# A change to a kernel

A Trainium2 kernel in Tile. Each change is traced through the code before it is run; then its result is given, and at the end why.

## The inputs

From the reference program:

~~~python
D_MODEL = 1024
BATCH = 1
SEQ = 512
DEPTH = 1
HEAD_DIM = 64
N_HEADS_MOBA = 8
N_HEADS_SB = 8
WIDTH_MOBA = N_HEADS_MOBA * HEAD_DIM
WIDTH_SB = N_HEADS_SB * HEAD_DIM
MOBA_BLOCK = 256
MOBA_TOPK = 3
MOBA_Q_CHUNK = 16
SB_Q_BLOCK = 128
REL_BUCKETS = 32
REL_MAX_DIST = 128
NORM_EPS = 1e-6
NEG_INF = -1e30
PROJ_SPLITS = [WIDTH_MOBA] * 4 + [WIDTH_SB] * 4 + [D_MODEL] * 2
IN_WIDTH = sum(PROJ_SPLITS)
SPLIT_POINTS = [int(c) for c in np.cumsum(PROJ_SPLITS)[:-1]]
kernel_name = "hybrid_moba_stickbreaking_block"
_drawn_inputs = setup_inputs
def setup_inputs(seed: int = 0) -> dict:
    key = jax.random.key(seed)
    ks = jax.random.split(key, 10)
    f32 = jnp.float32
    x = jax.random.normal(ks[0], (BATCH, SEQ, D_MODEL), f32)
    norm_w = 1.0 + 0.02 * jax.random.normal(ks[1], (DEPTH, D_MODEL), f32)
    w_in = jax.random.normal(ks[2], (DEPTH, D_MODEL, IN_WIDTH), f32) * D_MODEL ** -0.5
    merge_gate_b = 0.01 * jax.random.normal(ks[3], (DEPTH, 2 * D_MODEL), f32)
    q_norm_w = 1.0 + 0.02 * jax.random.normal(ks[4], (DEPTH, HEAD_DIM), f32)
    k_norm_w = 1.0 + 0.02 * jax.random.normal(ks[5], (DEPTH, HEAD_DIM), f32)
    rel_bias = 0.2 * jax.random.normal(ks[6], (N_HEADS_MOBA, REL_BUCKETS), f32)
    w_up_moba = jax.random.normal(ks[7], (DEPTH, WIDTH_MOBA, D_MODEL), f32) * WIDTH_MOBA ** -0.5
    w_up_sb = jax.random.normal(ks[8], (DEPTH, WIDTH_SB, D_MODEL), f32) * WIDTH_SB ** -0.5
    w_out = jax.random.normal(ks[9], (DEPTH, D_MODEL, D_MODEL), f32) * D_MODEL ** -0.5
    return {"x": x, "norm_w": norm_w, "w_in": w_in, "merge_gate_b": merge_gate_b,
            "q_norm_w": q_norm_w, "k_norm_w": k_norm_w, "rel_bias": rel_bias,
            "w_up_moba": w_up_moba, "w_up_sb": w_up_sb, "w_out": w_out}
def setup_inputs(seed=0):
    import zlib
    import numpy as np
    out = dict(_drawn_inputs(seed))
    spreads = {}
    factors = {'norm_w': 7.659,
     'merge_gate_b': 42.633,
     'q_norm_w': 8.0,
     'k_norm_w': 8.0,
     'rel_bias': 6.823}
    for name, (base, spread) in spreads.items():
        noise = np.random.default_rng([zlib.crc32(name.encode()), seed]).standard_normal(out[name].shape)
        drawn = base * np.exp(spread * noise) if base else spread * noise
        out[name] = __import__('jax').numpy.asarray(drawn.astype(out[name].dtype))
    for name, factor in factors.items():
        out[name] = (out[name] * factor).astype(out[name].dtype)
    return out
~~~

## The kernel

This version passes the check below.

~~~python
from contextlib import ExitStack, nullcontext
import numpy as np
import concourse.bass as bass
import concourse.tile as tile
from concourse import mybir
from concourse._compat import with_exitstack
F32 = mybir.dt.float32
F32R = mybir.dt.float32r
BF16 = mybir.dt.bfloat16
AF = mybir.ActivationFunctionType
ALU = mybir.AluOpType
AX = mybir.AxisListType
P = 128
S = 512
HS = S // 2
D = 1024
KT = D // P
NT = S // P
H = 8
HD = 64
BUCKETS = 32
MAX_DIST = 128
EPS = 1e-6
BIG = 1e30
TW = S + P
SM = 32
WARM = 9
AT = {3: 6, 2: 3, 1: 0, 0: 2}
PQ = 10 * 32
TERMS = {"T1": ("11", "12"), "T2": ("22", "T1"), "T3": ("22", "12"), "T4": ("21", "T2")}
BLOCKS = [b + h for b in ("11", "21", "12", "22") for h in "ab"]
OUT = [b + h for b in ("11", "21", "T2", "T1", "T3", "22", "T4") for h in "ab"]
SUMS = {(4, 1): ("T1a",), (5, 1): ("T1b",), (6, 1): ("T2a",)}
Y_SUMS = {0: ("T2b",), 2: ("T3a", "T3b"), 5: ("T4a", "T4b")}
FRONT = ("g:0", "g:1", "g:2", "g:3", "g:4", "g:5", "g:6")
FILLS = ("q:0", "k:0", "za:0", "",
         "za:1", "q:1", "g:7", "",
         "k:1", "za:2", "g:8", "",
         "q:2", "za:3", "g:9", "",
         "k:2", "q:3", "zb:0", "g:10",
         "zb:1", "k:3", "up:0", "g:11",
         "zb:2", "g:12", "up:1", "g:13",
         "zb:3", "g:14", "up:2", "up:3",
         "g:15")
@with_exitstack
def hybrid_layer(ctx: ExitStack, tc: tile.TileContext, x, xT, w, rel, out):
    nc = tc.nc
    V, A, G, T = nc.vector, nc.scalar, nc.gpsimd, nc.tensor
    PSUM = bass.MemoryType.PSUM
    cp = ctx.enter_context(tc.tile_pool(name="cp", bufs=1))
    wp = ctx.enter_context(tc.tile_pool(name="wp", bufs=3))
    xp = ctx.enter_context(tc.tile_pool(name="xp", bufs=8))
    vp = ctx.enter_context(tc.tile_pool(name="vp", bufs=8))
    gp = ctx.enter_context(tc.tile_pool(name="gp", bufs=30))
    tp = ctx.enter_context(tc.tile_pool(name="tp", bufs=4))
    dp = ctx.enter_context(tc.tile_pool(name="dp", bufs=1, space=bass.MemoryType.DRAM))
    pp = ctx.enter_context(tc.tile_pool(name="pp", bufs=2, space=PSUM))
    BANKS = {"pj": 2, "s": 6}
    def bank(tag, name):
        return pp.tile([P, S], F32, tag=tag, bufs=BANKS[tag], name=name)
    def slot(name, dt=F32):
        return gp.tile([P, S], dt, tag="g", name=name)
    x0 = cp.tile([P, SM + S], F32, name="x0")
    raw0 = wp.tile([P, 1024], F32, tag="wr", bufs=3, name="wr0")
    nc.sync.dma_start(x0[:, :SM + P], xT[:, :SM + P])
    nc.scalar.dma_start(raw0[:, :S], w[0][:, :S])
    warm = tp.tile([P, P], BF16, tag="sx", bufs=2, name="warm")
    V.memset(warm, 0.0)
    half = cp.tile([P, NT], F32, name="half")
    G.memset(half, -0.5)
    spare = cp.tile([P, NT], F32, name="spare")
    A.activation(spare, half, AF.Copy)
    e_dr = dp.tile([H, TW], F32, name="e_dr")
    rb = cp.tile([H, BUCKETS], F32, name="rb")
    sm = x0[:, :SM]
    nw, mb, qw, kw = sm[:, 0:8], sm[:, 8:24], sm[:, 24:25], sm[:, 25:26]
    ahead, low, sums = [], {}, {}
    turn_of = cp.tile([1, 1], F32, name="turn_of")
    WO = w.shape[0] - len(BLOCKS)
    WV, VOUT = 8, [("v", b + h) for b in ("11", "22", "T2", "21", "T3", "T1", "T4") for h in "ab"]
    stream = list(range(WV)) + list(range(16, 16 + len(FRONT))) + VOUT + list(range(16 + len(FRONT), WO)) + OUT
    def block(name, base):
        return w[base + BLOCKS.index(name)]
    def load_v(name, part, after):
        t = vp.tile([P, H // 2, 2, P], F32, tag="v", name=f"v{name}{part}").rearrange("p a b d -> p (a b d)")
        sums["v", name + part] = t
        with tc.issue_after(after):
            return nc.gpsimd.dma_start(t, block(TERMS[name][0] + part, WV)).ins
    def add_v(name, part, after):
        if name == "T4":
            sums["v", "T4" + part] = sums["v", "T2" + part]
        two = TERMS[name][1] if name != "T4" else "21"
        src = sums["v", two + part] if two[0] == "T" else block(two + part, WV)
        with tc.issue_after(after):
            return nc.gpsimd.dma_start(sums["v", name + part], src, accum_op=ALU.add).ins
    def each(step, names, after):
        for name in names:
            for half in "ab":
                after = step(name, half, after)
        return after
    def sum_w(names, done):
        with tc.issue_after(G.tensor_copy(turn_of, done[:1, :1].bitcast(F32)).ins):
            for n in range(2):
                for name in names:
                    if n == 0:
                        sums[name] = vp.tile([P, H // 2, 2, P], F32, tag="v", name=name).rearrange("p a b d -> p (a b d)")
                    blk = TERMS[name[:2]][n]
                    src = sums[blk + name[2]] if blk[0] == "T" else w[WO + BLOCKS.index(blk + name[2])]
                    nc.gpsimd.dma_start(sums[name], src, **({"accum_op": ALU.add} if n else {}))
    count = [0]
    def load_w():
        while len(ahead) < 3 and count[0] < len(stream):
            ahead.append(fetch_w(count[0]))
            count[0] += 1
        return ahead.pop(0)
    def fetch_w(c):
        cuts = ((0, 512), (512, 1024)) if c < 2 else ((0, 1024),)
        item = stream[c]
        if item in sums:
            raw = sums[item]
        else:
            src = w[item] if isinstance(item, int) else block(item[1], WV) if item[0] == "v" else block(item, WO)
            raw = wp.tile([P, 1024], F32, tag="wr", bufs=3, name=f"wr{c}") if c else raw0
            for a, b in cuts:
                if a == 0 and 0 < c < 4:
                    raw_x(2 * c)
                if a or c:
                    nc.sync.dma_start(raw[:, a:b], src[:, a:b])
                if a == 0 and c < 4:
                    for k in (0, 1) if c == 0 else (2 * c + 1,):
                        raw_x(k)
        hi = wp.tile([P, 1024], F32R, tag="wh", name=f"wh{c}")
        lo = wp.tile([P, 1024], F32R, tag="wl", name=f"wl{c}")
        if c == 0:
            low[c] = load_x(0)
        for a, b in cuts:
            A.activation(hi[:, a:b], raw[:, a:b], AF.Copy)
            with tc.issue_after(low[0]) if c == 0 else nullcontext():
                low[c] = V.tensor_tensor(lo[:, a:b], raw[:, a:b], hi[:, a:b].bitcast(F32), op=ALU.subtract).ins
        return hi, lo
    xH, xL = [], []
    xraw = {}
    def raw_x(k):
        if k == 0:
            xraw[k] = x0[:, SM:]
            nc.sync.dma_start(x0[:, SM + P:], xT[:, SM + P:SM + S])
        else:
            xraw[k] = slot(f"xr{k}")
            nc.sync.dma_start(xraw[k], xT[:, SM + k * S:SM + (k + 1) * S])
        if k == 4:
            nc.sync.dma_start(rb, rel)
    def load_x(k):
        raw = xraw[k]
        h = xp.tile([P, S], F32R, tag="xh", name=f"xh{k}")
        l = xp.tile([P, S], F32R, tag="xl", name=f"xl{k}")
        if k == 0:
            for cs in (slice(0, P), slice(P, S)):
                V.tensor_scalar(h[:, cs], raw[:, cs], nw[:, k:k + 1], None, op0=ALU.mult)
        else:
            A.activation(h, raw, AF.Copy, scale=nw[:, k:k + 1])
        last = V.scalar_tensor_tensor(l, raw, nw[:, k:k + 1], h.bitcast(F32), op0=ALU.mult, op1=ALU.subtract)
        xH.append(h)
        xL.append(l)
        return last.ins
    pw = bank("pj", "pwarm")
    for i in range(WARM):
        T.matmul(pw.rearrange("p (i t) -> p i t", t=P), warm, warm.unsqueeze(1).to_broadcast([P, NT, P]),
                 start=True, stop=True)
    GROUPS = (("s", "s", "s", "s"), ("s", "s", "pj", "pj"))
    end, guard = [None], [None]
    def mm3(ps, aH, aL, bH, bL, start, stop, on=False):
        with tc.issue_after(guard[0]) if guard[0] and start else nullcontext():
            T.matmul(ps, aH, bL, start=start, stop=False, skip_group_check=on)
        T.matmul(ps, aL, bH, start=False, stop=False, skip_group_check=on)
        end[0] = T.matmul(ps, aH, bH, start=False, stop=stop, skip_group_check=on).ins
    def section_tc(group, name, first=False, hooks=None):
        ps = [bank(GROUPS[group][t], f"{name}{t}") for t in range(NT)]
        for c in range(4):
            hi, lo = load_w()
            if first:
                for k in (2 * c, 2 * c + 1)[c == 0:]:
                    load_x(k)
            if first and c == 0:
                opening(ps, hi, lo)
            for kk, t in steps(c) if not first or c else ():
                k = 2 * c + kk
                cs = slice(kk * S, (kk + 1) * S)
                ts = slice(t * P, (t + 1) * P)
                mm3(ps[t], xH[k][:, ts], xL[k][:, ts], hi[:, cs], lo[:, cs], k == 0, k == KT - 1)
            if hooks and c in hooks:
                hooks[c]()
        return ps
    def section_k(hooks):
        psr = bank("pj", "psR")
        ps = [bank(GROUPS[1][t], f"ka{t}") for t in range(NT)]
        w_of = [load_w()]
        for c in range(4):
            tiles = ((0, range(3)), (1, range(3)), (0, (3,)), (1, (3,))) if c == 0 else ((c, range(NT)),) if c > 1 else ()
            for n, (cc, ts_of) in enumerate(tiles):
                if cc == len(w_of):
                    w_of.append(load_w())
                hi, lo = w_of[cc]
                for at, (kk, t) in enumerate([(kk, t) for t in ts_of for kk in range(2)] if cc == 3 else
                                             [(kk, t) for kk in range(2) for t in ts_of]):
                    k = 2 * cc + kk
                    cs, ts = slice(kk * S, (kk + 1) * S), slice(t * P, (t + 1) * P)
                    mm3(ps[t], xH[k][:, ts], xL[k][:, ts], hi[:, cs], lo[:, cs], k == 0, k == KT - 1)
                    if c == 0 and n == 1 and at == 0:
                        spread_rows(psr)
            hooks[c]()
        return ps
    def opening(ps, hi, lo):
        for k in range(2):
            for n, (x, y) in enumerate(((xH, hi), (xL, hi), (xH, lo))):
                for t in range(NT):
                    T.matmul(ps[t], x[k][:, t * P:(t + 1) * P], y[:, k * S:(k + 1) * S],
                             start=(k == 0 and n == 0), stop=False)
    def steps(c, n=NT):
        if c == 3:
            return [(kk, i) for i in range(n) for kk in range(2)]
        return [(kk, i) for kk in range(2) for i in range(n)]
    last = {}
    ss = cp.tile([P, 2, NT], F32, name="ss")
    r = cp.tile([P, NT], F32, name="r")
    ms = cp.tile([P, NT], F32, name="ms")
    ones = cp.tile([P, P], F32R, name="ones")
    spare_ones = cp.tile([P, P], F32, name="spare_ones")
    G.memset(spare_ones, 1.0)
    A.activation(ones, spare_ones, AF.Copy)
    def row_norm():
        for t in range(NT):
            for m in range(2):
                xn = slot(f"xn{t}{m}")
                nc.sync.dma_start(xn, x[t * P:(t + 1) * P, m * S:(m + 1) * S])
                A.activation(xn, xn, AF.Square, accum_out=ss[:, m, t:t + 1])
        with tc.issue_after(last["table"]):
            G.tensor_tensor(ms, ss[:, 0, :], ss[:, 1, :], op=ALU.add)
        G.tensor_scalar(ms, ms, 1.0 / D, EPS, op0=ALU.mult, op1=ALU.add)
        G.tensor_tensor(r, ms, half, op=ALU.pow)
    begin = cp.tile([P, S + P + 1], F32, name="begin")
    G.memset(begin, 0.0)
    for cs, base in ((slice(0, S), S - P - 1), (slice(S, S + P + 1), 0)):
        G.affine_select(out=begin[:, cs], in_=begin[:, cs], pattern=[[-1, cs.stop - cs.start]],
                        compare_op=ALU.not_equal, fill=1.0, base=base, channel_multiplier=1)
    short = cp.tile([P, 3, P + 1], F32, name="om_short")
    for n, value in enumerate((1.0, 0.0, 1.0)):
        G.memset(short[:, n, P:], value)
    oms = [cp.tile([P, S + 1], F32, name=f"om{i}") for i in range(2)]
    for om in oms:
        G.memset(om[:, S:], 1.0)
    e_sb = cp.tile([H, TW], F32, name="e_sb")
    G.memset(e_sb, BIG)
    def bias_table():
        for b, m, n in _t5_runs():
            last["table"] = G.tensor_scalar(e_sb[:, m:m + n], rb[:, b:b + 1].to_broadcast([H, n]), -1.0, 1.0,
                                            op0=ALU.mult, op1=ALU.mult).ins
        nc.gpsimd.dma_start(e_dr, e_sb)
    ps_qa = section_tc(0, "qa", first=True, hooks={0: bias_table, 3: row_norm})
    loaded = each(load_v, ("T1", "T2"), G.tensor_scalar(ms, ms, HD * EPS, None, op0=ALU.mult).ins)
    R = cp.tile([P, S], F32, name="R")
    rr = [cp.tile([P, NT], dt, name=f"rr{n}") for n, dt in enumerate((F32R, F32))]
    A.activation(rr[0], r, AF.Copy)
    V.tensor_tensor(rr[1], r, rr[0].bitcast(F32), op=ALU.subtract)
    diag = [slot(f"diag{n}", F32R) for n in range(2)]
    eye = begin[:, S - P - 1:S - 1]
    V.tensor_tensor(diag[0].rearrange("p (t q) -> p t q", t=NT), eye.unsqueeze(1).to_broadcast([P, NT, P]),
                    rr[0].bitcast(F32).unsqueeze(2).to_broadcast([P, NT, P]), op=ALU.mult)
    for t in range(NT):
        A.activation(diag[1][:, t * P:(t + 1) * P], eye, AF.Copy, scale=rr[1][:, t:t + 1])
    def spread_rows(ps):
        T.matmul(ps, ones, diag[1], start=True, stop=False)
        T.matmul(ps, ones, diag[0], start=False, stop=True)
        A.activation(R, ps, AF.Copy)
    def normalize(k):
        raw = xraw[k]
        V.scalar_tensor_tensor(raw, raw, nw[:, k:k + 1], R, op0=ALU.mult, op1=ALU.mult)
        A.activation(xH[k], raw, AF.Copy)
        V.tensor_tensor(xL[k], raw, xH[k].bitcast(F32), op=ALU.subtract)
    mixed = {}
    def mix_x(k):
        a, b = xraw[k], xraw[k + 4]
        left, right = slice(0, HS), slice(HS, S)
        V.tensor_tensor(b[:, right], a[:, right], b[:, right], op=ALU.subtract)
        V.tensor_tensor(a[:, right], a[:, left], a[:, right], op=ALU.subtract)
        V.tensor_tensor(a[:, left], b[:, right], a[:, left], op=ALU.subtract)
        V.tensor_tensor(b[:, left], b[:, left], a[:, left], op=ALU.add)
        h = tp.tile([P, 4 * PQ], F32R, tag="pt", bufs=4, name=f"mx{k}")
        if k < 2:
            l = tp.tile([P, 4 * PQ], F32R, tag="turned", bufs=2, name=f"ml{k}")
            l = [l[:, n * S:(n + 1) * S] for n in range(2)]
        else:
            l = [tp.tile([P, S], F32R, tag=("p3", "sx")[n], bufs=2, name=f"ml{k}{n}") for n in range(2)]
        for n, raw in enumerate((a, b)):
            hi, lo = h[:, n * S:(n + 1) * S], l[n]
            A.activation(hi, raw, AF.Copy)
            V.tensor_tensor(lo, raw, hi.bitcast(F32), op=ALU.subtract)
            for cs, name in ((left, ("S2", "S4")[n]), (right, ("S3", "S1")[n])):
                mixed[name, k] = hi[:, cs], lo[:, cs]
    def load_bias(h):
        bt = oms[h % 2][:, :S]
        nc.sync.dma_start(bt, bass.AP(tensor=e_dr.tensor, offset=e_dr.offset + h * TW, ap=[[1, P], [1, S]]))
        return bt
    def blocks(a):
        return a.rearrange("p (i t) -> p i t", t=P)
    def mirror(a):
        return blocks(a)[:, :, ::-1]
    def head_norm(ps, name, after=None, behind=None):
        st = tp.tile([P, NT, H], F32, tag="st", bufs=2, name=f"{name}st")
        for t in range(NT):
            sq = tp.tile([P, S], F32, tag="sx", bufs=2, name=f"{name}sq{t}")
            A.activation(sq, ps[t], AF.Square)
            V.reduce_sum(st[:, t, :], sq.rearrange("p (h d) -> p h d", h=H), axis=AX.X)
            with tc.issue_after(after) if after else nullcontext():
                G.tensor_scalar(st[:, t, :], st[:, t, :], ms[:, t:t + 1], None, op0=ALU.add)
            last[name] = after = G.tensor_tensor(st[:, t, :], st[:, t, :], half[:, :1].to_broadcast([P, H]),
                                                 op=ALU.pow).ins
            if behind and t in behind:
                after = behind[t](after)
        return st
    def head_rows(ps, name, st):
        rows = []
        for t in range(NT):
            n = slot(f"{name}n{t}")
            V.tensor_tensor(n.rearrange("p (h d) -> p h d", h=H), ps[t].rearrange("p (h d) -> p h d", h=H),
                            st[:, t, :].unsqueeze(2).to_broadcast([P, H, HD]), op=ALU.mult)
            rows.append(n)
        return rows
    def split(ps, name, scale):
        hi, lo = slot(f"{name}h", F32R), slot(f"{name}l", F32R)
        A.activation(hi, ps, AF.Copy, scale=scale)
        V.scalar_tensor_tensor(lo, ps, scale, hi.bitcast(F32), op0=ALU.mult, op1=ALU.subtract)
        return hi, lo
    def flip(rows, name):
        dr = dp.tile([S, S], F32, name=f"{name}dr")
        for half in range(2):
            tr = vp.tile([P, H // 2, 2, P], F32, tag="v", name=f"{name}t{half}")
            tr = tr.rearrange("p a b d -> p (a b d)").rearrange("p (k i r) -> p k i r", k=8, i=NT)
            for i in range(NT):
                V.transpose(tr[:, :, i, :], rows[i][:, half * 256:(half + 1) * 256].rearrange("p (k c) -> p k c", k=8))
            for a in range(4):
                nc.sync.dma_start(bass.AP(tensor=dr.tensor, offset=dr.offset + half * 256 * S + a * P,
                                          ap=[[S, 32], [32 * S, 8], [1, P]]),
                                  tr[a * 32:(a + 1) * 32].rearrange("c k i r -> c k (i r)"))
        return dr
    def fetch(dr, name):
        res = []
        for p in range(H // 2):
            res.append(slot(f"{name}T{p}"))
            with tc.issue_after(summed[-1]):
                nc.gpsimd.dma_start(res[p], dr[p * P:(p + 1) * P, :])
        return res
    def by_block(a):
        return a.rearrange("p i (a r) -> p i a r", a=4)
    def split_flipped(raws, name):
        res = []
        for p, raw in enumerate(raws):
            hi, lo = slot(f"{name}{p}h", F32R), slot(f"{name}{p}l", F32R)
            src = raw.rearrange("p (a i r) -> p i a r", a=4, i=NT)
            h, l = (by_block(blocks(x)) for x in (hi, lo))
            if name == "qa":
                whole = slot(f"{name}{p}")
                A.activation(by_block(mirror(whole)), src, AF.Copy, scale=nqk)
                src, h, l = whole, hi, lo
            A.activation(h, src, AF.Copy)
            V.tensor_tensor(l, src, h.bitcast(F32), op=ALU.subtract)
            res.append((hi, lo))
        return res
    nqk = cp.tile([P, 1], F32, name="nqk")
    G.tensor_scalar(nqk, qw, -HD ** 0.5, kw, op0=ALU.mult, op1=ALU.mult)
    st, qa, ka, summed = {}, [], [], []
    def norm(ps, name, **order):
        st[name] = head_norm(ps, name, **order)
    def spread(ps, name):
        with tc.issue_after(low[count[0] - 2]):
            rows = head_rows(ps, name, st[name])
        flipped[name] = flip(rows, name)
    flipped, raws = {}, {}
    def bring(name):
        raws[name] = fetch(flipped[name], name)
    ps_ka = section_k({0: lambda: norm(ps_qa, "qa", after=loaded, behind={
                                           1: lambda after: each(add_v, ("T1",), after),
                                           3: lambda after: summed.append(each(load_v, ("T3",), each(add_v, ("T2",), after)))}),
                                       1: lambda: (normalize(0), normalize(1)),
                                       2: lambda: (normalize(2), normalize(3)),
                                       3: lambda: (normalize(4), normalize(5), normalize(6), normalize(7),
                                                   spread(ps_qa, "qa"))})
    home = ["s"]
    def chunk_ct(name):
        hi, lo = load_w()
        ps = bank(home[0], name)
        for k in range(KT):
            ks = slice(k * P, (k + 1) * P)
            mm3(ps, hi[:, ks], lo[:, ks], xH[k], xL[k], k == 0, k == KT - 1)
        return ps
    def scores(br, p, q, k, res):
        (qh, ql), (kh, kl) = q[p], k[p]
        for grp in ((3,), (2,), (1, 0)):
            ps = [bank("s", f"s{br}{2 * p + b}{grp[0]}") for b in range(2)]
            c = 0
            for i in grp:
                n = (i + 1) * P
                for m, (x, y) in enumerate(((qh, kl), (ql, kh), (qh, kh))):
                    for b in range(2):
                        o = slice(b * HD, (b + 1) * HD)
                        T.matmul(ps[b][:, c:c + n], x[o, i * P:(i + 1) * P], y[o, :n], start=m == 0, stop=m == 2)
                for b in range(2):
                    res[2 * p + b][i] = ps[b][:, c:c + n]
                c += n
            for b in range(2):
                res[2 * p + b][grp] = ps[b][:, :c]
    def row_tiles(br, h):
        p10 = tp.tile([P, 3 * P], F32, tag="p1", bufs=2, name=f"p{br}{h}1")
        return {3: tp.tile([P, S], F32, tag="p3", bufs=2, name=f"p{br}{h}3"),
                2: tp.tile([P, 3 * P], F32, tag="p2", bufs=2, name=f"p{br}{h}2"),
                1: p10[:, :2 * P], 0: p10[:, 2 * P:], (1, 0): p10}
    def softmax(h, sc, bias):
        rows = row_tiles("a", h)
        m = tp.tile([P, 3, NT], F32, tag="m", bufs=4, name=f"m{h}")
        for two in ((3, 2), (1, 0)):
            for i in two:
                n = (i + 1) * P
                V.tensor_tensor_reduce(rows[i], sc[i], bias[:, S - n:], scale=1.0, scalar=3e38, op0=ALU.add,
                                       op1=ALU.min, accum_out=m[:, 0, i:i + 1])
                A.activation(rows[i], rows[i], AF.Exp, bias=m[:, 0, i:i + 1], scale=-1.0, accum_out=m[:, 1, i:i + 1])
            V.reciprocal(m[:, 2, two[1]:two[0] + 1], m[:, 1, two[1]:two[0] + 1])
            for i in two:
                V.tensor_scalar(rows[i], rows[i], m[:, 2, i:i + 1], None, op0=ALU.mult)
        return rows
    evicted = []
    def stick(h, sc, bias):
        rows = row_tiles("b", h)
        for i in (3, 2):
            n = (i + 1) * P
            om = oms[i - 2]
            with tc.issue_after(evicted[-1]):
                A.activation(om[:, S - n:S], sc[i], AF.Sigmoid, scale=-1.0)
            A.activation(rows[i], sc[i], AF.Sigmoid)
            sx = tp.tile([P, S], F32, tag="sx", bufs=2, name=f"sx{h}{i}")
            V.tensor_tensor_scan(sx[:, n - 1::-1] if n == S else sx[:, :n][:, ::-1], om[:, S + 1 - n:][:, ::-1],
                                 begin[:, S - n:S][:, ::-1], 0.0, op0=ALU.mult, op1=ALU.add)
            V.tensor_tensor(rows[i], rows[i], sx[:, :n], op=ALU.mult)
        z, p = (a.rearrange("p (n c) -> p n c", n=3) for a in (sc[1, 0], rows[1, 0]))
        with tc.issue_after(evicted[-1]):
            A.activation(short[:, :, :P], z, AF.Sigmoid, scale=-1.0)
        A.activation(p, z, AF.Sigmoid)
        n = 3 * (P + 1) - 1
        sx = tp.tile([P, S], F32, tag="sx", bufs=2, name=f"sx{h}1")
        V.tensor_tensor_scan(sx[:, :n][:, ::-1], short.rearrange("p n c -> p (n c)")[:, 1:][:, ::-1],
                             begin[:, S + P + 1 - n:][:, ::-1], 0.0, op0=ALU.mult, op1=ALU.add)
        V.tensor_tensor(p, p, sx[:, :n + 1].rearrange("p (n c) -> p n c", n=3)[:, :, :P], op=ALU.mult)
        return rows
    def turn(br, h, rows):
        turned = tp.tile([P, 4, 10, 32], F32, tag="turned", bufs=2, name=f"turned{br}{h}")
        for i, n in ((3, 4), (2, 3), ((1, 0), 3)):
            at = AT[i if i in (3, 2) else 1]
            V.transpose(turned[:, :, at:at + n, :].rearrange("p q j r -> p j q r"),
                        rows[i].rearrange("p (j q c) -> p j q c", j=n, q=4))
        return turned
    def put(br, h, turned):
        dr = dp.tile([P, 4 * PQ], F32, tag="pd", bufs=4, name=f"pd{br}{h}")
        for a in range(4):
            nc.sync.dma_start(bass.AP(tensor=dr.tensor, offset=dr.offset + a * PQ,
                                      ap=[[4 * PQ, 32], [32 * 4 * PQ, 4], [1, PQ]]),
                              turned[a * 32:(a + 1) * 32].rearrange("c q k r -> c q (k r)"))
        return dr
    def get(br, h, dr):
        pt = tp.tile([P, 4 * PQ], F32, tag="pt", bufs=4, name=f"pt{br}{h}")
        nc.scalar.dma_start(pt, dr)
        return pt
    ocol = {}
    def weighted(tag, br, p, vv, pts):
        po = bank(tag, f"po{br}{p}")
        for j, i, n in ((3, 3, 1), (2, 2, 2), (1, 1, 3), (0, 1, 3), (0, 0, 1)):
            for b in range(2):
                o, c = slice(b * HD, (b + 1) * HD), (2 * p + b) * HD
                at = AT[i] + j
                src = pts[b].rearrange("p (a n r) -> p a n r", a=4, r=32)[:, :, at:at + 3 * (n - 1) + 1:3, :]
                with tc.issue_after(end[0]):
                    guard[0] = T.matmul(po[o, :].rearrange("p (a n r) -> p a n r", a=4, r=32)[:, :, i:i + n, :],
                                        vv[j][:, c:c + HD], src, start=j == NT - 1, stop=j == 0,
                                        skip_group_check=True).ins
        ocol[br, p] = u = slot(f"o{br}{p}")
        dst, z = (by_block((mirror if br == "a" else blocks)(x)) for x in (u, zr[br, p]))
        V.tensor_tensor(dst, po.rearrange("p (a i r) -> p a i r", a=4, i=4).rearrange("p a i r -> p i a r"), z,
                        op=ALU.mult)
    zr, qb, kb = {}, [], []
    def f_z(br, p):
        ps = chunk_ct(f"z{br}{p}")
        zr[br, p] = slot(f"z{br}{p}")
        A.activation(zr[br, p], ps, AF.Sigmoid)
        V.tensor_tensor(zr[br, p], ps, zr[br, p], op=ALU.mult)
    def f_q(p):
        qb.append(split(chunk_ct(f"qb{p}"), f"qb{p}", HD ** -0.5))
    def f_k(p):
        kb.append(split(chunk_ct(f"kb{p}"), f"kb{p}", 1.0))
    gates = {}
    def f_g(i):
        ps = chunk_ct(f"gl{i}")
        g = slot(f"gl{i}")
        evicted.append(A.activation(g, ps, AF.Sigmoid, bias=mb[:, i:i + 1]).ins)
        gates[i] = g
    for i, word in enumerate(FRONT):
        f_g(int(word.split(":")[1]))
        if i == 0:
            norm(ps_ka, "ka", after=summed[0])
            mix_x(0)
        elif i == 1:
            mix_x(1)
            summed.append(each(add_v, ("T3",), last["ka"]))
        elif i == 2:
            bring("qa")
            mix_x(2)
        elif i == 3:
            spread(ps_ka, "ka")
            mix_x(3)
        elif i == 4:
            bring("ka")
        elif i == 5:
            qa.extend(split_flipped(raws["qa"], "qa"))
    def product(ps, a, start):
        for c in range(2):
            hi, lo = load_w()
            for kk, t in ([(kk, t) for kk in range(2) for t in range(2)] if c == 0 else
                          [(kk, t) for t in range(2) for kk in range(2)]):
                k = 2 * c + kk
                ts, cs = slice(t * P, (t + 1) * P), slice(kk * S, (kk + 1) * S)
                mm3(ps[t], a[k][0][:, ts], a[k][1][:, ts], hi[:, cs], lo[:, cs], start and k == 0, k == 3, True)
    def values():
        v_of = {}
        for br in "ab":
            two = [vp.tile([P, H // 2, 2, P], F32, tag="v", name=f"v{br}s{t}").rearrange("p a b d -> p (a b d)")
                   for t in range(2)]
            v_of[br] = [two[t // 2][:, t % 2 * S:(t % 2 + 1) * S] for t in range(NT)]
        a11, a12 = ([(xH[k + d][:, :HS], xL[k + d][:, :HS]) for k in range(4)] for d in (0, 4))
        a22 = [(xH[k + 4][:, HS:], xL[k + 4][:, HS:]) for k in range(4)]
        s1, s2, s3, s4 = ([mixed[f"S{n}", k] for k in range(4)] for n in (1, 2, 3, 4))
        X, Z, Y = ([bank("s", f"v{n}{t}") for t in range(2)] for n in "xzy")
        product(X, a11, True)
        for t in range(2):
            A.activation(v_of["a"][t], X[t], AF.Copy)
        product(Y, s4, True)
        top = [slot(f"vb{t}") for t in range(2)]
        for t in range(2):
            A.activation(top[t], Y[t], AF.Copy)
        product(X, s2, False)
        for t in range(2):
            V.tensor_tensor(top[t], top[t], X[t], op=ALU.subtract)
        each(add_v, ("T4",), last["ka"])
        product(Z, a12, True)
        for t in range(2):
            V.tensor_tensor(v_of["a"][t], Z[t], v_of["a"][t], op=ALU.add)
        ka.extend(split_flipped(raws["ka"], "ka"))
        product(X, s3, False)
        low_b = [slot(f"vc{t}") for t in range(2)]
        for t in range(2):
            A.activation(low_b[t], X[t], AF.Copy)
        Y = [bank("s", f"vw{t}") for t in range(2)]
        product(Y, s1, True)
        for t in range(2):
            V.tensor_tensor(v_of["b"][2 + t], Y[t], low_b[t], op=ALU.subtract)
        for t in range(2):
            V.tensor_tensor(v_of["b"][t], Y[t], top[t], op=ALU.add)
        product(X, a22, False)
        for t in range(2):
            A.activation(v_of["a"][2 + t], X[t], AF.Copy)
        return v_of
    v_of = values()
    oH, oL = {}, {}
    def split_o(br, p):
        u = ocol[br, p]
        oH[br, p] = slot(f"oh{br}{p}", F32R)
        oL[br, p] = slot(f"ol{br}{p}", F32R)
        A.activation(oH[br, p], u, AF.Copy)
        V.tensor_tensor(oL[br, p], u, oH[br, p].bitcast(F32), op=ALU.subtract)
    yH, yL = [], []
    sH, sL, s3 = [], [], []
    def up(br, c):
        hi, lo = load_w()
        us = [bank(home[0] if br == "a" or 2 * c + u > 5 else "s", f"y{br}{2 * c + u}") for u in range(2)]
        order = [(u, p) for u in range(2) for p in range(4)]
        if br == "b" and c == 0:
            order.sort(key=lambda at: (max(at[1], 1), at))
        for u, p in order:
            ks = slice((u * 4 + p) * P, (u * 4 + p + 1) * P)
            mm3(us[u], hi[:, ks], lo[:, ks], oH[br, p], oL[br, p], p == 0, p == 3)
        for u, ps in enumerate(us):
            n = 2 * c + u
            g = gates[n if br == "a" else 8 + n]
            V.tensor_tensor(g, ps, g, op=ALU.mult)
            if br == "b":
                V.tensor_tensor(g, g, gates[n], op=ALU.add)
                split_y(n)
                if n in Y_SUMS:
                    sum_w(Y_SUMS[n], yH[n])
    def split_y(n):
        g = gates[8 + n]
        yH.append(xp.tile([P, S], F32R, tag="xh", name=f"yh{n}"))
        yL.append(xp.tile([P, S], F32R, tag="xl", name=f"yl{n}"))
        part(yH[n], yL[n], g, slice(0, HS))
    def part(hi, lo, raw, cs, at=None):
        at = at or cs
        A.activation(hi[:, at], raw[:, cs], AF.Copy)
        V.tensor_tensor(lo[:, at], raw[:, cs], hi[:, at].bitcast(F32), op=ALU.subtract)
    def sums_21(k):
        d, a, b = gates[k], gates[8 + k], gates[12 + k]
        V.tensor_tensor(d[:, :HS], a[:, :HS], a[:, HS:], op=ALU.subtract)
        V.tensor_tensor(a[:, HS:], a[:, HS:], b[:, HS:], op=ALU.subtract)
        V.tensor_tensor(a[:, :HS], a[:, HS:], a[:, :HS], op=ALU.subtract)
        sH.append(slot(f"sh{k}", F32R))
        sL.append(slot(f"sl{k}", F32R))
        part(sH[k], sL[k], a, slice(0, S))
    def sum_4(k):
        a, b = gates[8 + k], gates[12 + k]
        V.tensor_tensor(b[:, :HS], b[:, :HS], a[:, :HS], op=ALU.add)
        part(yH[k], yL[k], b, slice(0, HS), slice(HS, S))
    def split_3(k):
        t = slot(f"s3{k}", F32R)
        s3.append((t[:, :HS], t[:, HS:]))
        part(*s3[k], gates[k], slice(0, HS))
    make = {"za": lambda i: f_z("a", i), "zb": lambda i: f_z("b", i), "q": f_q, "k": f_k, "g": f_g,
            "up": lambda i: up("a", i)}
    fills = [[(kind, int(i)) for kind, i in (word.split(":") for word in part.split())] for part in FILLS]
    def fill(tag="pj"):
        home[0] = tag
        for kind, i in fills.pop(0):
            make[kind](i)
    PAIRS = [("a", p) for p in range(H // 2)] + [("b", p) for p in range(H // 2)]
    done = {}
    def head(m, b):
        return PAIRS[m][0], 2 * PAIRS[m][1] + b
    def finish(m, tag="s"):
        br, p = PAIRS[m]
        weighted(tag, br, p, v_of[br], [done.pop((m, b)) for b in range(2)])
        split_o(br, p)
    for m, (br, p) in enumerate(PAIRS):
        q, k = (qa, ka) if br == "a" else (qb, kb)
        sc = {h: {} for h in (2 * p, 2 * p + 1)}
        with tc.issue_after(end[0]):
            scores(br, p, q, k, sc)
        if m > 1:
            finish(m - 2, "pj")
        for b in range(2):
            h = 2 * p + b
            bias = load_bias(h) if br == "a" else None
            done[m, b] = put(br, h, turn(br, h, (softmax if br == "a" else stick)(h, sc[h], bias)))
            fill()
            if not b:
                done[m, 0] = get(*head(m, 0), done[m, 0])
        for b in range(2):
            if not b:
                done[m, 1] = get(*head(m, 1), done[m, 1])
            if (m, b) in SUMS:
                sum_w(SUMS[m, b], done[m, b])
            fill("pj" if (b or not fills[1]) and m < 7 else "s")
    fill()
    for m in (6, 7):
        finish(m)
    assert not fills
    for c in range(4):
        up("b", c)
    left, right = slice(0, HS), slice(HS, S)
    A11 = [(yH[k][:, left], yL[k][:, left]) for k in range(4)]
    A12 = [(yH[k + 4][:, left], yL[k + 4][:, left]) for k in range(4)]
    A22 = [(yH[k + 4][:, right], yL[k + 4][:, right]) for k in range(4)]
    S4 = [(yH[k][:, right], yL[k][:, right]) for k in range(4)]
    def rows_of(r, c, t):
        return slice((2 * r + t) * P, (2 * r + t + 1) * P), slice(c * S, (c + 1) * S)
    def residual(r, c):
        res = []
        for t in range(2):
            res.append(slot(f"xres{r}{c}{t}"))
            nc.sync.dma_start(res[t], x[rows_of(r, c, t)])
        return res
    def store(res, r, c, late=True):
        for t in range(2):
            ts, ms = rows_of(r, c, t)
            if late:
                nc.gpsimd.dma_start(res[t], x[ts, ms], accum_op=ALU.add)
            nc.sync.dma_start(out[ts, ms], res[t])
    def take(ps, name):
        res = [slot(f"{name}{t}") for t in range(2)]
        for t in range(2):
            A.activation(res[t], ps[t], AF.Copy)
        return res
    def add(res, a, b, op=ALU.add):
        for t in range(2):
            V.tensor_tensor(res[t], a[t], b[t], op=op)
    X, Z = ([bank("s", f"{n}{t}") for t in range(2)] for n in ("ox", "oz"))
    product(X, A11, True)
    for k in range(4):
        sums_21(k)
        if k == 1:
            r11 = take(X, "r11")
    S1 = [(sH[k][:, right], sL[k][:, right]) for k in range(4)]
    S2 = [(sH[k][:, left], sL[k][:, left]) for k in range(4)]
    product(Z, A12, True)
    add(r11, Z, r11)
    store(r11, 0, 0)
    r12 = residual(0, 1)
    product(X, S2, False)
    for k in range(4):
        split_3(k)
    add(r12, r12, X, ALU.subtract)
    Y = [bank("s", f"oy{t}") for t in range(2)]
    product(Y, S1, True)
    r22 = take(Y, "r22")
    for k in range(4):
        sum_4(k)
    product(X, s3, False)
    for k in range(4, KT):
        part(yH[k], yL[k], gates[8 + k], right)
    add(r22, r22, X, ALU.subtract)
    store(r22, 1, 1)
    r21 = residual(1, 0)
    V.tensor_tensor(r21[1][:, right], X[1][:, right], r21[1][:, right], op=ALU.add)
    product(Y, S4, False)
    add(r12, Y, r12)
    store(r12, 0, 1, False)
    last = bank("pj", "last")
    parts = ((0, X[0], 0, S), (1, X[1], 0, HS), (1, last, HS, S))
    for c in range(2):
        hi, lo = load_w()
        for t, ps, a, b in parts:
            for kk in range(2):
                k = 2 * c + kk
                ts, cs = slice(t * P, (t + 1) * P), slice(kk * S + a, kk * S + b)
                mm3(ps[:, :b - a], A22[k][0][:, ts], A22[k][1][:, ts], hi[:, cs], lo[:, cs], ps is last and k == 0,
                    k == 3, True)
            if c:
                V.tensor_tensor(r21[t][:, a:b], ps[:, :b - a], r21[t][:, a:b], op=ALU.add)
                nc.sync.dma_start(out[(2 + t) * P:(3 + t) * P, a:b], r21[t][:, a:b])
def _t5_runs():
    dist = S - 1 - np.arange(S)
    exact = BUCKETS // 2
    nf = np.maximum(dist, 1).astype(np.float32)
    large = exact + (np.log(nf / np.float32(exact)) / np.float32(np.log(MAX_DIST / exact))
                     * (BUCKETS - exact)).astype(np.int32)
    bucket = np.where(dist < exact, dist, np.minimum(large, BUCKETS - 1))
    edges = [0] + [int(m) for m in np.flatnonzero(np.diff(bucket)) + 1] + [S]
    return [(int(bucket[a]), a, b - a) for a, b in zip(edges, edges[1:])]
def _layout(x, norm_w, w_in, merge_gate_b, q_norm_w, k_norm_w, rel_bias, w_up_moba, w_up_sb, w_out):
    x2 = np.ascontiguousarray(x[0])
    xT = x2.T.reshape(KT, P, S).transpose(1, 0, 2).reshape(P, KT * S)
    win = w_in[0]
    parts = []
    def rows(a):
        parts.append(a.reshape(-1, 2, P, S).transpose(0, 2, 1, 3).reshape(-1, P, 1024))
    def cols(a):
        parts.append(a.reshape(KT, P, -1, P).transpose(2, 1, 0, 3).reshape(-1, P, 1024))
    def cut(c, n=S):
        return win[:, c:c + n]
    def ups(a):
        return a.reshape(4, P, 4, 2, P).transpose(2, 1, 3, 0, 4).reshape(4, P, 1024)
    for c in (0, 512, 1024, 3072):
        rows(cut(c))
    ua, ub = ups(w_up_moba[0]), ups(w_up_sb[0])
    first = {"za": 1536, "g": 4096, "q": 2048, "k": 2560, "zb": 3584}
    for kind, i in (word.split(":") for word in " ".join(FRONT + FILLS).split()):
        if kind == "up":
            parts.append(ua[int(i):int(i) + 1])
        else:
            cols(cut(first[kind] + int(i) * P, P))
    parts.append(ub)
    for m in range(2):
        rows(w_out[0][:, m * S:(m + 1) * S])
    w = np.ascontiguousarray(np.concatenate(parts, axis=0))
    small = np.zeros((P, SM), np.float32)
    small[:, 0:8] = norm_w[0].reshape(KT, P).T
    small[:, 8:24] = merge_gate_b[0].reshape(16, P).T
    small[:, 24] = np.tile(q_norm_w[0], 2)
    small[:, 25] = np.tile(k_norm_w[0], 2)
    xT = np.ascontiguousarray(np.concatenate([small, xT], axis=1))
    return {"x": x2, "xT": xT, "w": w, "rel": np.ascontiguousarray(rel_bias)}
def kernel(**inputs):
    import concourse.bacc as bacc
    from concourse.bass_utils import run_bass_kernel_spmd
    arrays = _layout(**{k: np.asarray(v) for k, v in inputs.items()})
    nc = bacc.Bacc("TRN2", target_bir_lowering=False, num_devices=1,
                   dynamic_dma_scratch_size=1024)
    feeds, args = {}, []
    for name, a in arrays.items():
        feeds[f"in_{name}"] = a
        args.append(nc.dram_tensor(f"in_{name}", a.shape, mybir.dt.from_np(a.dtype), kind="ExternalInput").ap())
    args.append(nc.dram_tensor("out_y", (S, D), F32, kind="ExternalOutput").ap())
    with tile.TileContext(nc) as tc:
        hybrid_layer(tc, *args)
    r = run_bass_kernel_spmd(nc, [feeds], core_ids=[0])
    return r.results[0]["out_y"].reshape(1, S, D)
~~~

## The check

Each version is built for the chip and then run in the instruction-level simulator with its race detector on. The run must end, and the outputs must be finite and agree with the reference within bounds. A version can fail by a data race, a semaphore race, a deadlock, NaN or inf, wrong values, a read of memory that it has not written, or a refusal by the build. The simulator fills memory that was never written with NaN and refuses most reads of bytes that still belong to an earlier tile. Tile gives a tile its slot at its first write; tiles of one tag take their slots in the order in which the code first writes them, while other ready work may be reordered; a deadlock over slots is found when the kernel is built.

## Change 1, to the kernel above

~~~diff
--- before.py
+++ after.py
@@ -33,14 +33,14 @@
 SUMS = {(4, 1): ("T1a",), (5, 1): ("T1b",), (6, 1): ("T2a",)}
 Y_SUMS = {0: ("T2b",), 2: ("T3a", "T3b"), 5: ("T4a", "T4b")}
 FRONT = ("g:0", "g:1", "g:2", "g:3", "g:4", "g:5", "g:6")
-FILLS = ("q:0", "k:0", "za:0", "",
-         "za:1", "q:1", "g:7", "",
-         "k:1", "za:2", "g:8", "",
-         "q:2", "za:3", "g:9", "",
-         "k:2", "q:3", "zb:0", "g:10",
-         "zb:1", "k:3", "up:0", "g:11",
-         "zb:2", "g:12", "up:1", "g:13",
-         "zb:3", "g:14", "up:2", "up:3",
+FILLS = ("za:0", "k:0 q:0", "", "",
+         "za:1", "g:7 q:1", "k:1", "",
+         "za:2", "g:8", "zb:0", "",
+         "za:3", "k:2 q:2", "g:9", "",
+         "zb:1", "g:10", "k:3 q:3", "",
+         "zb:2", "g:11", "up:0", "",
+         "zb:3", "g:12", "up:1", "",
+         "g:13", "g:14", "up:2", "up:3",
          "g:15")
 @with_exitstack
 def hybrid_layer(ctx: ExitStack, tc: tile.TileContext, x, xT, w, rel, out):
@@ -77,33 +77,39 @@
     ahead, low, sums = [], {}, {}
     turn_of = cp.tile([1, 1], F32, name="turn_of")
     WO = w.shape[0] - len(BLOCKS)
-    WV, VOUT = 8, [("v", b + h) for b in ("11", "22", "T2", "21", "T3", "T1", "T4") for h in "ab"]
-    stream = list(range(WV)) + list(range(16, 16 + len(FRONT))) + VOUT + list(range(16 + len(FRONT), WO)) + OUT
-    def block(name, base):
-        return w[base + BLOCKS.index(name)]
-    def load_v(name, part, after):
-        t = vp.tile([P, H // 2, 2, P], F32, tag="v", name=f"v{name}{part}").rearrange("p a b d -> p (a b d)")
-        sums["v", name + part] = t
+    SEVEN = ("11", "22", "T2", "21", "T3", "T1", "T4")
+    HALVES = {"v": "ab", "q": ("",)}
+    BASE = {"v": 8, "q": 16}
+    VOUT, QOUT = ([(kind, b + h) for b in SEVEN for h in HALVES[kind]] for kind in "vq")
+    stream = list(range(8)) + list(range(20, 20 + len(FRONT))) + VOUT + QOUT + list(range(20 + len(FRONT), WO)) + OUT
+    def block(name, kind):
+        if kind == "q":
+            return w[BASE[kind] + BLOCKS.index(name + "a") // 2]
+        return w[BASE.get(kind, WO) + BLOCKS.index(name)]
+    def wide(name):
+        return vp.tile([P, H // 2, 2, P], F32, tag="v", name=name).rearrange("p a b d -> p (a b d)")
+    def load_sum(kind, name, part, after):
+        sums[kind, name + part] = t = wide(f"{kind}{name}{part}")
         with tc.issue_after(after):
-            return nc.gpsimd.dma_start(t, block(TERMS[name][0] + part, WV)).ins
-    def add_v(name, part, after):
+            return nc.gpsimd.dma_start(t, block(TERMS[name][0] + part, kind)).ins
+    def add_sum(kind, name, part, after):
         if name == "T4":
-            sums["v", "T4" + part] = sums["v", "T2" + part]
+            sums[kind, "T4" + part] = sums[kind, "T2" + part]
         two = TERMS[name][1] if name != "T4" else "21"
-        src = sums["v", two + part] if two[0] == "T" else block(two + part, WV)
+        src = sums[kind, two + part] if two[0] == "T" else block(two + part, kind)
         with tc.issue_after(after):
-            return nc.gpsimd.dma_start(sums["v", name + part], src, accum_op=ALU.add).ins
-    def each(step, names, after):
+            return nc.gpsimd.dma_start(sums[kind, name + part], src, accum_op=ALU.add).ins
+    def each(step, kind, names, after):
         for name in names:
-            for half in "ab":
-                after = step(name, half, after)
+            for half in HALVES[kind]:
+                after = step(kind, name, half, after)
         return after
     def sum_w(names, done):
         with tc.issue_after(G.tensor_copy(turn_of, done[:1, :1].bitcast(F32)).ins):
             for n in range(2):
                 for name in names:
                     if n == 0:
-                        sums[name] = vp.tile([P, H // 2, 2, P], F32, tag="v", name=name).rearrange("p a b d -> p (a b d)")
+                        sums[name] = wide(name)
                     blk = TERMS[name[:2]][n]
                     src = sums[blk + name[2]] if blk[0] == "T" else w[WO + BLOCKS.index(blk + name[2])]
                     nc.gpsimd.dma_start(sums[name], src, **({"accum_op": ALU.add} if n else {}))
@@ -119,7 +125,7 @@
         if item in sums:
             raw = sums[item]
         else:
-            src = w[item] if isinstance(item, int) else block(item[1], WV) if item[0] == "v" else block(item, WO)
+            src = w[item] if isinstance(item, int) else block(item[1], item[0]) if isinstance(item, tuple) else block(item, "o")
             raw = wp.tile([P, 1024], F32, tag="wr", bufs=3, name=f"wr{c}") if c else raw0
             for a, b in cuts:
                 if a == 0 and 0 < c < 4:
@@ -256,7 +262,7 @@
                                             op0=ALU.mult, op1=ALU.mult).ins
         nc.gpsimd.dma_start(e_dr, e_sb)
     ps_qa = section_tc(0, "qa", first=True, hooks={0: bias_table, 3: row_norm})
-    loaded = each(load_v, ("T1", "T2"), G.tensor_scalar(ms, ms, HD * EPS, None, op0=ALU.mult).ins)
+    loaded = each(load_sum, "v", ("T1", "T2"), G.tensor_scalar(ms, ms, HD * EPS, None, op0=ALU.mult).ins)
     R = cp.tile([P, S], F32, name="R")
     rr = [cp.tile([P, NT], dt, name=f"rr{n}") for n, dt in enumerate((F32R, F32))]
     A.activation(rr[0], r, AF.Copy)
@@ -378,8 +384,8 @@
     def bring(name):
         raws[name] = fetch(flipped[name], name)
     ps_ka = section_k({0: lambda: norm(ps_qa, "qa", after=loaded, behind={
-                                           1: lambda after: each(add_v, ("T1",), after),
-                                           3: lambda after: summed.append(each(load_v, ("T3",), each(add_v, ("T2",), after)))}),
+                                           1: lambda after: each(add_sum, "v", ("T1",), after),
+                                           3: lambda after: summed.append(each(load_sum, "v", ("T3",), each(add_sum, "v", ("T2",), after)))}),
                                        1: lambda: (normalize(0), normalize(1)),
                                        2: lambda: (normalize(2), normalize(3)),
                                        3: lambda: (normalize(4), normalize(5), normalize(6), normalize(7),
@@ -490,7 +496,7 @@
         A.activation(zr[br, p], ps, AF.Sigmoid)
         V.tensor_tensor(zr[br, p], ps, zr[br, p], op=ALU.mult)
     def f_q(p):
-        qb.append(split(chunk_ct(f"qb{p}"), f"qb{p}", HD ** -0.5))
+        qb.append(split(q_raw[p // 2][:, p % 2, :], f"qb{p}", HD ** -0.5))
     def f_k(p):
         kb.append(split(chunk_ct(f"kb{p}"), f"kb{p}", 1.0))
     gates = {}
@@ -506,7 +512,7 @@
             mix_x(0)
         elif i == 1:
             mix_x(1)
-            summed.append(each(add_v, ("T3",), last["ka"]))
+            summed.append(each(add_sum, "v", ("T3",), last["ka"]))
         elif i == 2:
             bring("qa")
             mix_x(2)
@@ -525,15 +531,15 @@
                 k = 2 * c + kk
                 ts, cs = slice(t * P, (t + 1) * P), slice(kk * S, (kk + 1) * S)
                 mm3(ps[t], a[k][0][:, ts], a[k][1][:, ts], hi[:, cs], lo[:, cs], start and k == 0, k == 3, True)
+    a11, a12 = ([(xH[k + d][:, :HS], xL[k + d][:, :HS]) for k in range(4)] for d in (0, 4))
+    a22 = [(xH[k + 4][:, HS:], xL[k + 4][:, HS:]) for k in range(4)]
+    s1, s2, s3, s4 = ([mixed[f"S{n}", k] for k in range(4)] for n in (1, 2, 3, 4))
     def values():
         v_of = {}
         for br in "ab":
             two = [vp.tile([P, H // 2, 2, P], F32, tag="v", name=f"v{br}s{t}").rearrange("p a b d -> p (a b d)")
                    for t in range(2)]
             v_of[br] = [two[t // 2][:, t % 2 * S:(t % 2 + 1) * S] for t in range(NT)]
-        a11, a12 = ([(xH[k + d][:, :HS], xL[k + d][:, :HS]) for k in range(4)] for d in (0, 4))
-        a22 = [(xH[k + 4][:, HS:], xL[k + 4][:, HS:]) for k in range(4)]
-        s1, s2, s3, s4 = ([mixed[f"S{n}", k] for k in range(4)] for n in (1, 2, 3, 4))
         X, Z, Y = ([bank("s", f"v{n}{t}") for t in range(2)] for n in "xzy")
         product(X, a11, True)
         for t in range(2):
@@ -545,7 +551,7 @@
         product(X, s2, False)
         for t in range(2):
             V.tensor_tensor(top[t], top[t], X[t], op=ALU.subtract)
-        each(add_v, ("T4",), last["ka"])
+        summed.append(each(add_sum, "v", ("T4",), last["ka"]))
         product(Z, a12, True)
         for t in range(2):
             V.tensor_tensor(v_of["a"][t], Z[t], v_of["a"][t], op=ALU.add)
@@ -554,17 +560,51 @@
         low_b = [slot(f"vc{t}") for t in range(2)]
         for t in range(2):
             A.activation(low_b[t], X[t], AF.Copy)
+        summed.append(each(add_sum, "q", ("T1",), each(load_sum, "q", ("T1",), summed[-1])))
         Y = [bank("s", f"vw{t}") for t in range(2)]
         product(Y, s1, True)
         for t in range(2):
             V.tensor_tensor(v_of["b"][2 + t], Y[t], low_b[t], op=ALU.subtract)
         for t in range(2):
             V.tensor_tensor(v_of["b"][t], Y[t], top[t], op=ALU.add)
+        summed.append(each(add_sum, "q", ("T2",), each(load_sum, "q", ("T2",), summed[-1])))
         product(X, a22, False)
         for t in range(2):
             A.activation(v_of["a"][2 + t], X[t], AF.Copy)
         return v_of
     v_of = values()
+    def product_ct(ps, a, start):
+        hi, lo = load_w()
+        for n in range(2):
+            for k in range(4):
+                ks = slice((2 * k + n) * P, (2 * k + n + 1) * P)
+                mm3(ps[:, n * HS:(n + 1) * HS], hi[:, ks], lo[:, ks], *a[k], start and n + k == 0, k == 3, True)
+    def queries():
+        q = [wide(f"qb{c}").rearrange("p (n t) -> p n t", n=2) for c in range(2)]
+        q11, q21, q12, q22 = (q[c][:, :, r * HS:(r + 1) * HS] for c in range(2) for r in range(2))
+        def cols(ps):
+            return ps.rearrange("p (n t) -> p n t", n=2)
+        X, Y, Z = (bank("s", f"q{n}") for n in "xyz")
+        product_ct(X, a11, True)
+        A.activation(q11, cols(X), AF.Copy)
+        product_ct(Y, s4, True)
+        A.activation(q12, cols(Y), AF.Copy)
+        summed.append(each(add_sum, "q", ("T3",), each(load_sum, "q", ("T3",), summed[-1])))
+        product_ct(X, s2, False)
+        V.tensor_tensor(q12, q12, cols(X), op=ALU.subtract)
+        each(add_sum, "q", ("T4",), summed[-1])
+        product_ct(Z, a12, True)
+        V.tensor_tensor(q11, cols(Z), q11, op=ALU.add)
+        product_ct(X, s3, False)
+        A.activation(q22, cols(X), AF.Copy)
+        Y = bank("s", "qw")
+        product_ct(Y, s1, True)
+        V.tensor_tensor(q22, cols(Y), q22, op=ALU.subtract)
+        V.tensor_tensor(q12, cols(Y), q12, op=ALU.add)
+        product_ct(X, a22, False)
+        A.activation(q21, cols(X), AF.Copy)
+        return q
+    q_raw = queries()
     oH, oL = {}, {}
     def split_o(br, p):
         u = ocol[br, p]
@@ -621,8 +661,8 @@
             "up": lambda i: up("a", i)}
     fills = [[(kind, int(i)) for kind, i in (word.split(":") for word in part.split())] for part in FILLS]
     def fill(tag="pj"):
-        home[0] = tag
         for kind, i in fills.pop(0):
+            home[0] = "s" if kind == "up" else tag
             make[kind](i)
     PAIRS = [("a", p) for p in range(H // 2)] + [("b", p) for p in range(H // 2)]
     done = {}
@@ -754,11 +794,15 @@
     for c in (0, 512, 1024, 3072):
         rows(cut(c))
     ua, ub = ups(w_up_moba[0]), ups(w_up_sb[0])
-    first = {"za": 1536, "g": 4096, "q": 2048, "k": 2560, "zb": 3584}
+    for c in range(0, S, HS):
+        for k in range(2):
+            block = win[k * S:(k + 1) * S, 2048 + c:2048 + c + HS]
+            parts.append(block.reshape(4, P, HS).transpose(1, 0, 2).reshape(1, P, 1024))
+    first = {"za": 1536, "g": 4096, "k": 2560, "zb": 3584}
     for kind, i in (word.split(":") for word in " ".join(FRONT + FILLS).split()):
         if kind == "up":
             parts.append(ua[int(i):int(i) + 1])
-        else:
+        elif kind in first:
             cols(cut(first[kind] + int(i) * P, P))
     parts.append(ub)
     for m in range(2):
~~~

### Trace

1. Hunks in order.
- `FILLS`: new order; `q:i` joins a k or g word; 33 entries.
- Helpers: `load_sum`, `add_sum`, `wide`, `block(name, kind)`; `QOUT` (7 items) enters `stream`; single chunks start at 20; tag "v" gains q sums.
- `fetch_w`, `loaded`, `ps_ka` hooks, `i == 1`: renames.
- `f_q`: reads SBUF `q_raw`, no weight load.
- `a11..s4` hoisted to function level.
- `values`: q T1, T2 loads and adds.
- `product_ct`, `queries`: four "s" banks, two "v" tiles, plus q T3 load and T3, T4 adds.
- `fill`: `up` uses "s".
- `_layout`: four q blocks at 16..19.

2. Weight stream. Blocks 0..15 are rows, 16..19 are q in order (c=0,k=0), (0,1), (256,0), (256,1) = 11, 21, 12, 22. `BLOCKS.index(name + "a") // 2` gives 0, 1, 2, 3 for these: match. FRONT is 20..26. The new FILLS hold 25 loading words (za 4, k 4, zb 4, g 9, up 4); `q` loads nothing and `elif kind in first` skips it. `queries` consumes 7 items, the length of `QOUT`. Operand order a11, s4, s2, a12, s3, s1, a22 against `SEVEN` equals that of `values`. Stream and consumers agree.

3. Is each sum named before the lookahead fetches it? `load_w` fills `ahead` to 3 and pops, so popping item n fetches up to n+2. A missing key would reach `BLOCKS.index("T2a")` and raise. With V0..V13, Q0..Q6: product 6 of `values` pops V10, V11 (fetch to V13); product 7 pops V12, V13 and fetches Q0, Q1, plain blocks. Query 1 fetches Q2 = T2, loaded before `product(X, a22, False)`. Query 2 fetches Q3. `load_sum` T3 follows; query 3 fetches Q4 = T3. `add_sum` T4 follows; query 4 fetches Q5 = T1; query 5 fetches Q6 = T4. The T4 add into the T2 tile is traced after the Q2 conversion read it. Every key exists in time.

4. Arithmetic of `queries`, with P1 = A11·B11. X = P1, then P1+S2·T2, then +S3·T3, then +A22·T4. S1 = A21−A22, S3 = A11−A21, S2 = S1−A11, S4 = A12+S2, T1 = B11+B12, T2 = B22+T1, T3 = B22+B12, T4 = B21+T2.
- q11 = P1 + A12·B21 = C11.
- q12 = S4·B22 − P1 − S2·T2 + S1·T1 = A12B22 − S2·T1 − P1 + S1·T1 = A12B22 + A11·T1 − P1 = C12.
- q22 = S1·T1 − P1 − S2·T2 − S3·T3; the A11 terms give −B11+T2−T3 = 0, A21 gives T1−T2+T3 = B12, A22 gives −T1+T2 = B22: C22.
- q21 = X final: A11 gives B11−T2+T3 = 0, A21 gives T2−T3 = B11, A22 gives −T2+T4 = B21: C21.
`ks = (2k+n)·128` picks column half n of row tile k in the (k, 256) layout. `q[c][:, n, r*HS:]` is channels c·256+n·128, so `q_raw[p // 2][:, p % 2, :]` is pair p. Correct values.

5. Two groups in one bank. `start and n + k == 0` sets the flag once. The Trainium skill, "PSUM — Partial Sum Buffer", gives this idiom: the first matmul clears the bank's bits, and the second group on disjoint columns (256..511) overwrites, then accumulates. Later `start=False` products add onto set bits, as intended. Each V instruction has one PSUM input; `split` reads an f32 SBUF view on partitions 0..127, legal for both engines.

6. The hoisted `s3`. Later, `sH, sL, s3 = [], [], []` rebinds it at function level, after `q_raw = queries()` has run. `split_3` appends to the fresh list. No clash.

7. Tag "v", 8 slots, in order of first write. Before `values`: vT1a, vT1b, vT2a, vT2b, vT3a, vT3b (6 long-lived); flip tiles pass through the other two and are freed after their DMAs. Then:
- vas0 (7th), vas1 not yet written; `v_of["a"][0..1]` both lie in `two[0]`.
- vT3a/b are read only by conversions V8, V9 (traced in products 4 and 5), then freed: live 5.
- qT1: 6. vT1a/b freed by V10, V11 conversions: 4.
- vbs1, vbs0: 6. qT2: 7, with vT2a/b held until V12, V13 conversions, traced in product 6's `load_w` calls: 5.
- vas1: 6. Live: four v tiles, qT1, qT2.
- qb0 (q11): 7. qb1 (q12): 8.
- qT3: ninth.

8. What frees a slot for qT3? The v tiles last through attention; qb0, qb1 last to `f_q`. qT2 is also T4, read at Q6. qT1 is read by the qT2 add and by the Q5 conversion `A.activation(hi, raw)`, traced at query 4. Q5 needs a "wh" slot (3 slots) and wh tiles are first written in code order, so Q5's hi comes after Q4's hi. Q4's hi reads `sums["q", "T3"]`, which needs qT3 written. Could qT3 go before qb1? Code order is `A.activation(q12, cols(Y), AF.Copy)` first, then `load_sum "q" T3`, so qb1 takes the eighth slot. Recount of the eight: vas0, vas1, vbs0, vbs1, qT1, qT2, qb0, qb1. Releases:
- qT1 needs wh(Q5), behind wh(Q4), behind qT3.
- qT2 needs wh(Q6), behind the same.
- qb0 needs q21 from the last product (Q6); qb1 needs products 3, 5, 6.
- vas0 needs `finish(3)`, whose output uses "g" slots and "pj" banks, and scores on "s" banks first written after "qw", which needs Q5. Fill chunks also need wh tiles after Q6.
Every release lies behind qT3's first write, and qT3 has no slot. The cycle is closed on every schedule.

9. Are `two` tiles really separate slots? Each `vp.tile` is [P, 1024] f32, two per branch, four in all; `v_of[br][t]` halves share a tile. The pool is `bufs=8`, and no call passes another `bufs`. The count of nine stands.

10. Remaining places. FILLS dependencies: pair m uses entries 4m..4m+3. q:0/k:0 at m=0, q:1/k:1 at m=1, q:2/k:2 at m=3, q:3/k:3 at m=4, each before scores at m=4..7. za:p is made at m=p, before `finish(p)` at m=p+2; zb:0..3 at m=2, 4, 5, 6, before finishes at m=6, 7 and after. up:0 is in m=5's third entry, after `finish(3)`. `not fills[1]` indexes validly through m=7. Tags "pt", "turned", "p3", "sx" now hold the mixed tiles until `queries` ends, ahead of their attention uses, which only delays. No pool grows.

11. Weighing. Stream, algebra, PSUM flags and names close. The one fault is the "v" tag: nine tiles must be live at `load_sum "q" T3`, and each of the eight holders is released only after the Q4 conversion that reads qT3. This is certain on every schedule and is found at build time, so the forecast is a deadlock over slots.

Verdict before the run: it deadlocks (chance of passing: 7 in 100).

### Result

The version deadlocked.

~~~text
DeadlockException: Deadlock detected!
Tile qT3_1326 (needed by I-1327, InstDMACopy from kernel.py::94) is waiting for a slot of tag 'v' of pool 'vp' (bufs=8); all of that tag's slots are held by qT1_1179, qT2_1220, qb0_1261, qb1_1262, vas0_969, vas1_970, vbs0_971, vbs1_972.
Tile wr39_1603 (needed by I-1604, InstDMACopy from kernel.py::134) is waiting for a slot of tag 'wr' of pool 'wp' (bufs=3); all of that tag's slots are held by wr36_1418, wr37_1450, wr38_1539.
If the tiles on a line above must be live at the same time, raise bufs= for their tag or give some of them another tag.
  line 829, in kernel: with tile.TileContext(nc) as tc:
~~~

## Trying a fix

Step 8 of the trace found it: `qT3_1326` waits on the eight named 'v' holders; `wr39_1603`, behind `wr36_1418` to `wr38_1539`, is downstream. Multiplying T1 before 21 and T3 puts its conversion ahead of T3's, freeing `qT1_1179` without a ninth slot.

~~~diff
--- before.py
+++ after.py
@@ -78,8 +78,8 @@
     turn_of = cp.tile([1, 1], F32, name="turn_of")
     WO = w.shape[0] - len(BLOCKS)
-    SEVEN = ("11", "22", "T2", "21", "T3", "T1", "T4")
+    SEVEN = {"v": ("11", "22", "T2", "21", "T3", "T1", "T4"), "q": ("11", "22", "T2", "T1", "21", "T3", "T4")}
     HALVES = {"v": "ab", "q": ("",)}
     BASE = {"v": 8, "q": 16}
-    VOUT, QOUT = ([(kind, b + h) for b in SEVEN for h in HALVES[kind]] for kind in "vq")
+    VOUT, QOUT = ([(kind, b + h) for b in SEVEN[kind] for h in HALVES[kind]] for kind in "vq")
     stream = list(range(8)) + list(range(20, 20 + len(FRONT))) + VOUT + QOUT + list(range(20 + len(FRONT), WO)) + OUT
     def block(name, kind):
@@ -594,12 +594,12 @@
         V.tensor_tensor(q12, q12, cols(X), op=ALU.subtract)
         each(add_sum, "q", ("T4",), summed[-1])
+        Y = bank("s", "qw")
+        product_ct(Y, s1, True)
+        A.activation(q22, cols(Y), AF.Copy)
+        V.tensor_tensor(q12, cols(Y), q12, op=ALU.add)
         product_ct(Z, a12, True)
         V.tensor_tensor(q11, cols(Z), q11, op=ALU.add)
         product_ct(X, s3, False)
-        A.activation(q22, cols(X), AF.Copy)
-        Y = bank("s", "qw")
-        product_ct(Y, s1, True)
-        V.tensor_tensor(q22, cols(Y), q22, op=ALU.subtract)
-        V.tensor_tensor(q12, cols(Y), q12, op=ALU.add)
+        V.tensor_tensor(q22, q22, cols(X), op=ALU.subtract)
         product_ct(X, a22, False)
         A.activation(q21, cols(X), AF.Copy)
~~~

T1's conversion is now traced in query 2, before `qT3` is written, and needs only the weight slots of query 1. Eight 'v' slots suffice, and T3 and T4 are named before queries 4 and 5 fetch them. The four sums keep their terms. The remaining risk is tag "g": `q:3` and `g:11` exceed 30 until scores 5 and 6 release pairs, and neither appears to close a cycle. A pass is likelier than a second deadlock. Chance of passing: 77 in 100.

The patched version passed the check.

The run confirms that eight "v" slots suffice and that the stream, sums and "g" tiles close no other cycle; the patched version was not run on a chip. The patch cures the fault and keeps the change's four-block queries. It gives up some lead for qT1, which is converted two products earlier. The order list and the product order were tested only together. `values` needs no such mend, since its sum tiles are written earlier.

## Why change 1 failed

A tile takes its slot at its first write, in code order within its tag; the check's statement gives this rule. A full tag is therefore safe only if some holder's last use can run before the waiting tile is written. Before the change the same pool held the value sums and the value tiles, with no query sums and no raw query tiles in it, so no ninth tile arose here.

On a chip. The build stops while the instructions are being ordered, so no program exists and nothing reaches a chip.

The trace in hindsight. Steps 7 and 8 decided it: their eight holders and the waiting tile are those of the message.

Step 7 is false in "V8, V9 (traced in products 4 and 5)". Product 4 pops V6 and V7, which fetches both V8 and V9; product 5 fetches V10 and V11. The count of nine is unchanged.

Step 10 did not count tag "g", whose demand passes its 30 slots at `q:3`; the passing run shows that this only delays.

The algebra of step 4 was run in another order, with q22 started from S1·T1. The block layout of step 2 and the single `start` flag of step 5 stand unchanged in the patched version, which passed the check.

To carry over. When a change adds long-lived tiles to a shared pool tag, count the live tiles at each first write. Where the count exceeds `bufs`, check whether every holder's last use lies behind the waiting tile, for instance through data, through the slots or the write order of this or another tag, or through an order that the kernel fixes, such as `issue_after`. One holder whose last use does not lie behind it is enough to let that tile in.
